# A change to a kernel

A Trainium2 kernel in raw Bass. Each change is traced through the code before it is run; then its result is given, and at the end why.

## The inputs

From the reference program:

~~~python
D_MODEL = 1024
BATCH = 1
SEQ = 256
DEPTH = 2
D_FF = 2816
FFN_HALF = 0.5
DN_HEAD_DIM = 128
DN_HEADS = D_MODEL // 128
DN_WIDTH = DN_HEADS * DN_HEAD_DIM
DN_CONV = 4
DN_CHUNK = 64
SB_HEAD_DIM = 128
SB_HEADS = D_MODEL // 128
SB_WIDTH = SB_HEADS * SB_HEAD_DIM
SB_BLOCK = 128
IN_SIZES = (3 * DN_WIDTH, DN_WIDTH, DN_HEADS, DN_HEADS, SB_WIDTH, SB_WIDTH, SB_WIDTH, D_MODEL, D_MODEL)
N_IN = 4 * DN_WIDTH + 2 * DN_HEADS + 3 * SB_WIDTH + 2 * D_MODEL
RMS_EPS = 1e-6
L2_EPS = 1e-6
HEAD_DIM = 64
MLA_HEADS = 6
MLA_NOPE = 64
MLA_ROPE = 32
MLA_V = 64
MLA_Q_RANK = 256
MLA_KV_RANK = 128
ROPE_THETA = 10000.0
MLA_Q_BLOCK = 128
MOBA_HEADS = 6
MOBA_BLOCK = 256
MOBA_TOPK = 3
MOBA_Q_CHUNK = 32
DIL_PATTERNS = ((128, 1), (512, 4), (2048, 16))
DIL_GROUP_HEADS = 4
DIL_HEADS = DIL_GROUP_HEADS * len(DIL_PATTERNS)
N_ALIBI = DIL_HEADS + MOBA_HEADS
N_BRANCHES = 3
NORM_EPS = 1e-6
NEG_INF = -1e30
MLA_IN = MLA_Q_RANK + MLA_KV_RANK + MLA_ROPE
MLA_OUT = MLA_HEADS * MLA_V
def setup_inputs(seed=0):
    out = dict(first_inputs(seed))
    for name, value in second_inputs(seed + 1).items():
        if name != "x":
            out[name + "_2"] = value
    return out
def setup_inputs(seed=0):
    import zlib
    import numpy as np
    out = dict(_drawn_inputs(seed))
    spreads = {}
    factors = {'ffn1_norm_2': 8.0,
     'mix_norm_2': 8.0,
     'q_norm_2': 8.0,
     'kv_norm_2': 8.0,
     'ffn2_norm_2': 8.0,
     'final_norm_2': 5.171}
    for name, (base, spread) in spreads.items():
        noise = np.random.default_rng([zlib.crc32(name.encode()), seed]).standard_normal(out[name].shape)
        drawn = base * np.exp(spread * noise) if base else spread * noise
        out[name] = jnp.asarray(drawn.astype(out[name].dtype))
    for name, factor in factors.items():
        out[name] = (out[name] * factor).astype(out[name].dtype)
    return out
~~~

## The kernel

This version passes the check below. Parts that the changes do not touch are left out, as marked.

~~~python
from contextlib import ExitStack
import numpy as np
import concourse.bass as bass
from concourse import mybir
F32 = mybir.dt.float32
F32R = mybir.dt.float32r
ACT = mybir.ActivationFunctionType
ALU = mybir.AluOpType
AX = mybir.AxisListType
ds = bass.ds
P = 128
D = 1024
KC = D // P
T = 256
NT = T // P
# ... lines 16 to 23 left out
HEADS = 8
# ... lines 25 to 56 left out
    at, where = 0, {}
# ... lines 58 to 92 left out
        self.base, self.loads, self.items, self.before = base, list(loads), items, before
# ... lines 94 to 121 left out
def build(nc, a, consts_dram, out_dram):
    where = const_table()[1]
    ncol = max(b for _, b in where.values())
    with ExitStack() as ctx:
        top = [(nc.sbuf_base + 63) // 64 * 64]
        def put(name, shape, dt=F32, at=None):
            here = top[0] if at is None else at
            t = nc.alloc_sbuf_tensor_at(name, [P] + shape, dt, offset=here)
            size = 4 * int(np.prod(shape))
            if at is None:
                top[0] = (here + size + 63) // 64 * 64
            assert here + size <= nc.sbuf_usable_end, (name, here + size, nc.sbuf_usable_end)
            return t
# ... lines 135 to 167 left out
        def sem(name):
            return ctx.enter_context(nc.semaphore(name))
# ... lines 170 to 214 left out
        def tok(c):
            return slice(P * c, P * c + P)
# ... lines 217 to 222 left out
        def cols(w, at, n=256):
# ... lines 224 to 226 left out
        def bring(sp, slot, dst, src, free=None):
# ... lines 228 to 288 left out
        def half(n):
            return slice(512 * n, 512 * n + 512)
        def turned_x(order, c):
            t, n = order[c]
            s = slice(4 * n, 4 * n + 4)
# ... lines 294 to 356 left out
        def first_ffn_act(act, p):
# ... lines 358 to 369 left out
            root_act(act, slice(0, NT))
# ... lines 371 to 392 left out
        def to_ffn_act(act, q, p):
# ... lines 394 to 408 left out
            root_act(act, slice(0, NT))
# ... lines 410 to 503 left out
        def ffn_sp(sp, p, f, gain_row, gate_w, gate_at, up_w, up_at, down_w):
            bring_gain(sp, p, gain_row)
            def gate_up(slot, u, h, j):
                dst = raw[slot][:, :].rearrange("p (k s n) -> p k s n", k=4, s=2)
                k = slice(4 * h, 4 * h + 4)
# ... lines 509 to 512 left out
            if f == 0:
                dst = raw[0][:, :].rearrange("p (k s n) -> p k s n", k=4, s=2)
                for k, signal in ((slice(0, 2), s_first), (slice(2, 4), loaded[0])):
# ... lines 516 to 528 left out
        def ffn_pe(pe, p, q, f):
            early = f == 0
            def gate_up(u, h, t, j, slot, first):
# ... lines 532 to 536 left out
                for k in range(4):
                    if early and first and h == 0 and t == 0 and k == 2:
# ... lines 539 to 545 left out
            def both(u, h, j, slot, first=False):
                if early and first and h == 0:
# ... lines 548 to 644 left out
                                         in1=gate_act[:, t, :], op0=ALU.mult, op1=ALU.mult).then_inc(s_hid[t], 1)
            def lo_hidden(u, par):
                dve.wait_ge(s_hhi, f * UNITS + (u + 1))
                dve.tensor_tensor(hid_lo[par][:, :, :], pair[6 + par], hid_hi[par][:, :, :].bitcast(F32),
                                  ALU.subtract).then_inc(s_hlo, 1)
            def unit(u, par, last=False):
                lo(u * 3 + 2, 2)
                hide(u, 0)
                hide(u, 1)
                if not last:
                    lo(u * 3 + 3, 0)
                lo_hidden(u, par)
                if not last:
                    lo(u * 3 + 4, 1)
            lo(3, 0)
            hide(0, 0)
            hide(0, 1)
            lo(4, 1)
            lo_hidden(0, 0)
            with dve.Fori(1, UNITS - 2, 2) as u:
                unit(u, 1)
                unit(u + 1, 0)
            unit(UNITS - 2, 1)
            unit(UNITS - 1, 0, True)
            def update(dve, q, c, order):
                update_dve(dve, q, c, order, p.base + (FFN_ITEMS + START), 0.5)
            return update
        def out_pe(pe, p, j0, ready, count, sizes):
            first = [sum(sizes[:i]) for i in range(len(sizes))]
            last = len(sizes) - 1
            def part(i, kk, t, n):
                slot = (j0 + i) % RING
                hi, lo = slot_view(w_hi[slot], sizes[i], D), slot_view(w_lo[slot], sizes[i], D)
                kc = first[i] + kk
                return product(pe, bank[2 * t + n][:, :], xn_hi[:, kc, tok(t)], xn_lo[:, kc, tok(t)],
                               hi[:, kk, half(n)], lo[:, kk, half(n)], kc == 0, kc == KC - 1, True)
            def item(i):
                pe.wait_ge(s_lo, p.base + (j0 + i + 1 + START))
                pe.wait_ge(ready, count + (first[i] // 2 + 1))
            for i in range(last - 1):
                item(i)
                for kk in range(sizes[i]):
                    for t in range(NT):
                        for n in range(2):
                            mm = part(i, kk, t, n)
                mm.then_inc(s_used, 1)
            def finish(pe, c, order):
                t, n = order[c]
                for i in (last - 1, last):
                    if c == 0:
                        item(i)
                    for kk in range(sizes[i]):
                        mm = part(i, kk, t, n)
                    if c == 3:
                        mm.then_inc(s_used, 1)
                if c < 3:
                    mm.then_inc(s_down, 1)
            return finish
        ob_hi = put("ob_hi", [KC, T], F32R, at=shared + 32768)
        ob_lo = put("ob_lo", [KC, T], F32R, at=shared + 24576)
        kT = put("dn_kT", [HEADS, T], at=shared)
        qT = put("dn_qT", [HEADS, T], at=shared + 8192)
        vT = put("dn_vT", [HEADS, T], at=shared + 16384)
        sq_ = put("sb_qT", [HEADS, T], at=shared + 24576)
        sk_ = put("sb_kT", [HEADS, T], at=shared + 32768)
        sv = put("sb_v", [NT, D], at=shared + 40960)
        zs = put("dn_z", [NT, D], at=shared + 40960)
        zs_first = put("dn_z_first", [NT, 512], at=consts_at + 4 * where["causal"][0])
        gate_b = put("gate_b", [KC, T], at=shared + 49152)
        gate_a = put("gate_a", [KC, T], at=shared)
        conv_acc = [put(f"conv_acc{r}", [2, T], at=shared + 53248 + 2048 * r) for r in range(2)]
        sb_sq = put("sb_squares", [4, P], at=shared + 51200)
        sb_tok = [put(f"sb_tokens{r}", [NT, 256], at=shared + 49152 + 4096 * r) for r in range(2)]
        Mi = put("l_t", [NT, HEADS, P], at=shared + 57344)
        At = put("attn_t", [NT, HEADS, P], at=shared + 65536)
        early = shared + 73728
        De = [put(f"decay{r}", [4, P], at=early + 2048 * r) for r in range(2)]
        egb = put("decay_rows", [4, P], at=early + 4096)
        gt = [put(f"log_rows{r}", [4, P], at=early + 6144 + 2048 * r) for r in range(2)]
        kq_sq = put("kq_squares", [4, P], at=early + 10240)
# ... lines 725 to 731 stand in the diff
        st1 = put("state1", [HEADS, P], at=shared + 61440)
        coupled = qT[:, :, 0:P]
        w1 = qT[:, :, 0:P]
        o_sq = [put(f"o_sq{c}", [HEADS, P], at=shared + 16384 + 4096 * c) for c in range(NT)]
        oa_hi = put("oa_hi", [KC, T], F32R, at=shared + 24576)
        oa_lo = put("oa_lo", [KC, T], F32R, at=shared + 32768)
        sticks = [put("stick0", [2, 384], at=gain_at), put("stick1", [2, 384], at=shared + 86016)]
        small_at = shared + 89088
        small = {}
        for name, n in (("u", 16), ("absu", 16), ("softp", 16), ("graw", 8), ("gcum", 8), ("key", 8),
                        ("lnss", 8), ("ninv", 8), ("negc", 8), ("kend", 8), ("ssk", 8), ("ssq", 8), ("sso", 8),
                        ("rso", 8), ("alog_e", 8), ("egc", 8)):
            small[name] = put("sm_" + name, [2, n], at=small_at)
            small_at += 8 * n
        sb_ss = put("sb_sums", [4], at=small_at)
        sb_root = put("sb_root", [4], at=small_at + 32)
        sb_rn = put("sb_rnorm", [4], at=small_at + 64)
        ba_rows = put("ba_rows", [T], at=small_at + 128)
        assert small_at + 128 + 1024 <= nc.sbuf_usable_end - 256
        l_dram = nc.dram_tensor("l_t_scratch", [P, NT * HEADS, P], F32, kind="Internal").ap()
        t_dram = nc.dram_tensor("inv_scratch", [P, NT * HEADS, 64], F32, kind="Internal").ap()
        u_dram = nc.dram_tensor("inv_t_scratch", [P, NT * HEADS, P], F32, kind="Internal").ap()
        s_read = sem("proj_read_act")
        s_readv = sem("proj_read_dve")
        s_tap = sem("conv_first_tap")
        s_conv = sem("conv_done")
        s_silu = sem("conv_silu")
        s_kqt = sem("kq_turned")
        s_ksq = sem("kq_squares")
        s_kss = sem("kq_sums")
        s_sm_d = sem("gates_dve")
        s_sm_a = sem("gates_act")
        s_sm_p = sem("gates_pe")
        s_bat = sem("ba_turned")
        s_gt = sem("log_rows")
        s_gb = sem("rows_spread")
        s_dm = sem("decay_logs")
        s_De = sem("decays")
        s_egb = sem("row_decays")
        s_kkq = sem("kk_kq")
        s_la = sem("l_and_attention")
        s_qd = sem("q_decayed")
        s_vt = sem("v_turned")
        s_r = sem("rhs_ready")
        s_zero = sem("scratch_zeroed")
        s_ld = sem("l_stored")
        s_blk = sem("blocks_loaded")
# ... lines 779 to 784 stand in the diff
        s_osq = sem("o_squares")
        s_oss = sem("o_sums")
        s_oroot = sem("o_root")
        s_on = sem("o_normed")
        s_oat = sem("o_turned")
        s_oalo = sem("oa_lower")
        s_sbsq = sem("sb_squares")
        s_sbss = sem("sb_sums")
        s_sbroot = sem("sb_root")
        s_sbt = sem("sb_turned")
        s_sbr = sem("sb_ready")
        s_z = sem("stick_scores")
        s_ln = sem("stick_logs")
        s_sp = sem("stick_softplus")
        s_R = sem("stick_sums")
        s_w = sem("stick_weights")
        s_pv = sem("stick_out")
        s_obhi = sem("ob_upper")
        s_oblo = sem("ob_lower")
        s_gsig = sem("gate_b_ready")
        s_mg = sem("merged_ready")
        s_mhi = sem("merged_upper")
        s_mlo = sem("merged_lower")
        N1 = len(MIX1)
        KINDS1 = [k for k, _ in MIX1]
        BY_DVE, BY_CONV = ("sbq", "sbk", "b"), ("k", "q", "v")
        READ_DVE = sum(k in BY_DVE for k in KINDS1[:-1])
        READ_ACT = N1 - 1 - READ_DVE - 12
        K0, BA0, Q0, V0 = (KINDS1.index(k) for k in ("k", "ba", "q", "v"))
        GB0, B0, GA0 = (KINDS1.index(k) for k in ("gb", "b", "ga"))
        SBQ, SBK, SBV, Z = ([j for j, k in enumerate(KINDS1) if k == kind] for kind in ("sbq", "sbk", "sbv", "z"))
        SPREAD0, PRODUCT0, VTURN0 = 13, 14, 14
        LEVEL0 = 28
        LATE = 27
        KQ_BANK = (7, 5)
        L5A, L5B, L6A, K0T, L6B, W0, S1, KS, W1, OUT = range(1, 11)
        X5_A, X6_A, W0_A, S1_A, W1_A = range(1, 6)
        U5_D, K0_D, U6_D, R1_D = range(1, 5)
        def read_by(j):
            if KINDS1[j] in BY_DVE:
                return s_readv, READ_DVE, sum(k in BY_DVE for k in KINDS1[:j + 1])
            if KINDS1[j] in BY_CONV:
                return s_conv, 12, sum(k in BY_CONV for k in KINDS1[:j + 1])
            return s_read, READ_ACT, sum(k not in BY_DVE + BY_CONV for k in KINDS1[:j + 1])
        def wait_read(engine, l, j):
            signal, per_layer, count = read_by(j)
            engine.wait_ge(signal, l * per_layer + count)
        def bring_phase(sp, p, parts, before=None):
            for j, (kind, arg) in enumerate(p.items):
                free = p.freed(j)
                if before is not None:
                    before(j)
                for dst, src in parts(kind, arg, raw[j % RING]):
                    bring(sp, j % RING, dst, src, free)
                    free = None
        def out_rows(w, slot, kc, n):
            return [(slot_view(slot, n, D), rows(w)[:, kc:kc + n, :])]
        def mixer1_sp(sp, pm, po, l):
            bring_gain(sp, pm, a["mix_norm"][l])
            def parts(kind, at, slot):
                if kind == "out":
                    return out_rows(a["w_out"][l], slot, at, 2)
                if kind == "out_half":
                    return out_rows(a["w_out"][l], slot, at, 1)
                n = 16 if kind == "ba" else 256
                w = {"a": "w_branch_a", "b": "w_branch_b"}.get(kind, "w_in")
                return [(slot_view(slot, KC, n), cols(a[w][l], at, n))]
            def before(j):
                if j == PRODUCT0 + 7:
                    store_l(sp, l, 0)
                if j == PRODUCT0 + 9:
                    store_l(sp, l, 1)
                    load_blocks(sp, l)
                if j == LEVEL0 + 3:
                    store_inverses(sp, l)
                if j == LEVEL0 + 4:
                    load_inverses(sp, l)
            bring_phase(sp, pm, parts, before)
            bring_phase(sp, po, parts)
        def store_l(sp, l, G):
            sp.wait_ge(s_la, l * 4 + (2 * G + 2))
            g = slice(4 * G, 4 * G + 4)
            sp.dma_start(l_dram.rearrange("p (c h) n -> p c h n", c=NT)[:, :, g, :], Mi[:, :, g, :]).then_inc(s_ld, 16)
        def load_blocks(sp, l):
            sp.wait_ge(s_ld, 32 * l + 32)
            sp.wait_ge(s_qd, l * 2 + 2)
            for b in range(4):
                s = slice(32 * b, 32 * b + 32)
# ... lines 873 to 891 stand in the diff
            for j in range(2, N1):
                kind, slot = KINDS1[j], j % RING
                if kind == "a":
                    by_tiles(pe, pm, j, pair[4], oa_hi, oa_lo, s_oalo, l * 4)
                    continue
                wait_read(pe, l, j - 2)
                if j == B0:
                    pe.wait_ge(s_oblo, l * 8 + 8)
                pe.wait_ge(s_lo, pm.base + (j + 1 + START))
                if kind == "ba":
                    mm = features(pe, slot, pair[j % 2][0:16, :, :], xn_hi, xn_lo, n=16, m=16)
                elif kind in ("sbq", "sbk", "sbv", "z"):
                    mm = tokens(pe, slot, pair[j % 2], xn_hi, xn_lo)
                elif kind == "b":
                    mm = features(pe, slot, pair[j % 2], ob_hi, ob_lo)
                else:
                    mm = features(pe, slot, pair[j % 2], xn_hi, xn_lo)
                mm.then_inc(s_used, 1)
                if 2 <= j - K0 <= 5:
                    turn_kq_pe(pe, l, j - K0 - 2)
                if 2 <= j - Q0 <= 5:
                    turn_kq_pe(pe, l, 4 + j - Q0 - 2)
                if j == K0:
                    turn_ba_pe(pe, l)
                if j == K0 + 9:
                    delta_gates_pe(pe, l)
                if 0 <= j - SPREAD0 < 4:
                    spread_pe(pe, l, j - SPREAD0)
                if 0 <= j - VTURN0 < 4:
                    turn_v_pe(pe, l, j - VTURN0)
                if 0 <= j - PRODUCT0 < 4:
                    products_pe(pe, l, j - PRODUCT0)
                for r in range(4):
                    if j == SBK[r] + 5:
                        stick_out_pe(pe, l, r)
                    if j == SBK[r] + 4:
                        stick_sums_pe(pe, l, r)
                    if j == SBK[r] + 2:
                        stick_scores_pe(pe, l, r)
                    if j == SBQ[r] + 1:
                        turn_sb_pe(pe, l, 2 * r)
                    if j == SBK[r] + 1:
                        turn_sb_pe(pe, l, 2 * r + 1)
                if j >= LEVEL0:
                    delta_pe(pe, l, j - LEVEL0)
            return out1_pe(pe, po, l)
        def turn_kq_pe(pe, l, n):
            src = (kT, qT)[n // 4]
            i = n % 4
            pe.wait_ge(s_silu, l * 12 + (n + 1))
            if n >= 2:
                pe.wait_ge(s_ksq, l * 8 + n - 1)
            for c in range(NT):
                for h in range(2):
                    mm = pe.transpose(b4[KQ_BANK[n % 2]][:, 2 * c + h, :], src[:, 2 * i + h, tok(c)], ident)
            mm.then_inc(s_kqt, 1)
        def turn_ba_pe(pe, l):
            wait_read(pe, l, BA0)
            for c in range(NT):
                mm = pe.transpose(bank[6][:, 64 + 16 * c:80 + 16 * c], ba_rows[0:16, tok(c)], ident[0:16, 0:16])
            mm.then_inc(s_bat, 1)
        def delta_gates_pe(pe, l):
            pe.wait_ge(s_sm_d, l * 3 + 2)
            g = small["graw"][:, :, :]
            pe.matmul(bank[6][:, 0:16], C["triu"], g, start=True, stop=True)
            pe.matmul(bank[6][:, 16:32], ones, g, start=True, stop=True).then_inc(s_sm_p, 1)
        def spread_pe(pe, l, p):
            pe.wait_ge(s_gt, l * 4 + (p + 1))
            if p:
                pe.wait_ge(s_dm, l * 4 + p)
            if p == 2:
                pe.wait_ge(s_egb, l * 2 + 1)
            pe.matmul(b4[2], ones, gt[p % 2][:, :, :], start=True, stop=True).then_inc(s_gb, 1)
        def key_products(p, i):
            return bank[(5, 7)[i] if p == 1 else 3 + i][:, :].rearrange("p (h a n) -> p h a n", h=2, a=2)
        def products_pe(pe, l, p):
            G, c = p // 2, p % 2
            pe.wait_ge(s_silu, l * 12 + (6 if G == 0 else 8))
            if p == 1:
                pe.wait_ge(s_ksq, l * 8 + 8)
            else:
                pe.wait_ge(s_la, l * 4 + (0, 0, 1, 3)[p])
            for h in range(4):
                kc = kT[:, 4 * G + h, tok(c)]
                o = key_products(p, h // 2)[:, h % 2]
                pe.matmul(o[:, 0, :], kc, kc, start=True, stop=True)
                mm = pe.matmul(o[:, 1, :], kc, qT[:, 4 * G + h, tok(c)], start=True, stop=True)
            mm.then_inc(s_kkq, 1)
        def turn_v_pe(pe, l, i):
            pe.wait_ge(s_silu, l * 12 + (8 + i + 1))
            if i:
                pe.wait_ge(s_r, l * 4 + i)
            else:
                pe.wait_ge(s_sm_d, l * 3 + 3)
            for h in range(2):
                for c in range(NT):
                    mm = pe.transpose(b4[6][:, 2 * h + c, :], vT[:, 2 * i + h, tok(c)], ident)
            mm.then_inc(s_vt, 1)
        def turn_sb_pe(pe, l, n):
            pe.wait_ge(s_readv, l * READ_DVE + (n + 1))
            if n:
                pe.wait_ge(s_sbr, l * 8 + n)
            else:
                pe.wait_ge(s_la, l * 4 + 2)
            for h in range(2):
                for t in range(NT):
                    mm = pe.transpose(b4[5][:, 2 * h + t, :], sb_tok[n % 2][:, t, P * h:P * h + P], ident)
            mm.then_inc(s_sbt, 1)
        def stick_bank(r, i):
            return bank[(6, 3)[r % 2] + i]
        def stick_scores_pe(pe, l, r):
            pe.wait_ge(s_sbr, l * 8 + (2 * r + 2))
            if r < 2:
                pe.wait_ge((s_r, s_la)[r], l * 4 + 4)
            else:
                pe.wait_ge(s_oblo, l * 8 + (2 * r - 2))
            for i in range(2):
                h, b = 2 * r + i, stick_bank(r, i)
                pe.matmul(b[:, 0:256], sk_[:, h, 0:P], sq_[:, h, :], start=True, stop=False, skip_group_check=True)
                pe.matmul(b[:, 256:384], sk_[:, h, P:T], sq_[:, h, P:T], start=False, stop=False,
                          skip_group_check=True).then_inc(s_z, 1)
        def stick_sums_pe(pe, l, r):
            for i in range(2):
                b, w = stick_bank(r, i), sticks[r % 2][:, i, :]
                pe.wait_ge(s_sp, l * 8 + (2 * r + i + 1))
                for out, m, src in ((slice(0, 256), "neg_tri", w[:, 0:256]),
                                    (slice(128, 256), "neg_ones", w[:, 256:384]),
                                    (slice(256, 384), "neg_tri", w[:, 256:384]),
                                    (slice(0, 128), "ident", C["sb_neg"][:, 0:P]),
                                    (slice(256, 384), "ident", C["sb_neg"][:, 0:P])):
                    mm = pe.matmul(b[:, out], C[m], src, start=False, stop=(m == "ident"), skip_group_check=True)
                mm.then_inc(s_R, 1)
        def stick_out_pe(pe, l, r):
            wait_read(pe, l, SBV[r])
            for i in range(2):
                h, b, w = 2 * r + i, stick_bank(r, i), sticks[r % 2][:, i, :]
                pe.wait_ge(s_w, l * 8 + (h + 1))
                v = sv[:, :, P * h:P * h + P]
                pe.matmul(b[:, 0:256], v[:, 0, :], w[:, 0:256], start=True, stop=False, skip_group_check=True)
                pe.matmul(b[:, 128:256], v[:, 1, :], w[:, 256:384], start=False, stop=True,
                          skip_group_check=True).then_inc(s_pv, 1)
        def small_blocks(b, m):
            return bank[b][:, :].rearrange("p (c h n) -> p c h n", c=512 // (HEADS * m), h=HEADS)
        def delta_pe(pe, l, step):
            a0, d0 = l * 5, l * 4
            every = [(c, h) for c in range(NT) for h in range(HEADS)]
            def eight(banks, lhs, rhs, start=True, stop=True):
                for h in range(HEADS):
# ... lines 1040 to 1046 stand in the diff
                        mm = pe.matmul(out[b + 32:b + 64, c, h, :], Mi[b:b + 32, c, h, b + 32:b + 64],
                                       Ti[b:b + 32, c, h, 0:32], start=True, stop=True)
# ... lines 1049 to 1054 stand in the diff
                    pe.matmul(out[32:64, c, h, :], Ui[32:64, c, h, 32:64], x5[32:64], start=True, stop=True)
                    for b in (0, 64):
                        mm = pe.matmul(out[b:b + 32, c, h, :], x5[b + 32:b + 64], Ui[b + 32:b + 64, c, h, b + 32:b + 64],
                                       start=True, stop=True)
                mm.then_inc(s_dnp, 1)
            if step == 2:
                pe.wait_ge(s_dnd, d0 + U5_D)
                pe.wait_ge(s_oblo, l * 8 + 6)
                for c, h in every:
                    mm = pe.matmul(small_blocks(6 + c, 64)[64:128, 0, h, :], Mi[0:64, c, h, 64:128], Ti[0:64, c, h, :],
                                   start=True, stop=True)
                mm.then_inc(s_dnp, 1)
                for h in range(HEADS):
                    mm = pe.transpose(b4[(2, 5)[h // 4]][:, h % 4, :], kT[:, h, tok(0)], ident)
                mm.then_inc(s_dnp, 1)
            if step == 3:
                pe.wait_ge(s_dna, a0 + X6_A)
                pe.wait_ge(s_oblo, l * 8 + 8)
                for c, h in every:
                    mm = pe.matmul(small_blocks(3 + c, 64)[0:64, 0, h, :], coupled[64:128, h, 64 * c:64 * c + 64],
                                   Ui[64:128, c, h, 64:128], start=True, stop=True)
                mm.then_inc(s_dnp, 1)
            if step == 4:
                pe.wait_ge(s_dnd, d0 + U6_D)
                pe.wait_ge(s_r, l * 4 + 4)
                eight((6, 7), lambda h: Ui[:, 0, h, :], lambda h: vT[:, h, tok(0)]).then_inc(s_dnp, 1)
            if step == 5:
                pe.wait_ge(s_dna, a0 + W0_A)
                eight((2, 5), lambda h: kT[:, h, tok(0)], lambda h: w0[:, h, :]).then_inc(s_dnp, 1)
            if step == 6:
                pe.wait_ge(s_dna, a0 + S1_A)
                eight((3, 4), lambda h: kT[:, h, tok(1)], lambda h: st1[:, h, :]).then_inc(s_dnp, 1)
            if step == 7:
                pe.wait_ge(s_dnd, d0 + R1_D)
                eight((6, 7), lambda h: Ui[:, 1, h, :], lambda h: vT[:, h, tok(1)]).then_inc(s_dnp, 1)
            if step == 8:
                eight((2, 5), lambda h: At[:, 0, h, :], lambda h: w0[:, h, :])
                pe.wait_ge(s_qd, l * 2 + 2)
                pe.wait_ge(s_dna, a0 + W1_A)
                for h in range(HEADS):
                    o = b4[(3, 4)[h // 4]][:, h % 4, :]
                    pe.matmul(o, qT[:, h, tok(1)], st1[:, h, :], start=True, stop=False)
                    mm = pe.matmul(o, At[:, 1, h, :], w1[:, h, :], start=False, stop=True)
                mm.then_inc(s_dnp, 1)
            if step == 11:
                for g in range(2):
                    pe.wait_ge(s_on, l * 2 + (g + 1))
                    for h in range(4 * g, 4 * g + 4):
                        for c in range(NT):
                            mm = pe.transpose(b4[(6, 7, 2, 3)[h // 2]][:, 2 * (h % 2) + c, :],
                                              (zs_first if h < 4 else zs)[:, c, P * h:P * h + P], ident)
                    mm.then_inc(s_oat, 1)
        def out1_pe(pe, po, l):
            for i in range(1, 4):
                pe.wait_ge(s_lo, po.base + (i + START))
                features(pe, (i - 1) % RING, pair[4 + i], oa_hi, oa_lo).then_inc(s_used, 1)
            wait_read(pe, l, GA0 + 3)
            return out_pe(pe, po, 3, s_mlo, l * 4, (2, 2, 1, 1, 1, 1))
        def mixer1_act(act, pm, po, q, l):
            act.wait_ge(s_rest, 16 * n_rest)
            if l == 0:
                act.dma_start(u_dram, zeros[:, :].bitcast(F32).unsqueeze(1).to_broadcast([P, NT * HEADS, P])
                              ).then_inc(s_zero, 16)
                act.dma_start(t_dram, zeros[:, 0:64].bitcast(F32).unsqueeze(1).to_broadcast([P, NT * HEADS, 64])
                              ).then_inc(s_zero, 16)
            def silu(j):
                act.wait_ge(s_conv, l * 12 + (j + 1))
                act.activation((kT, qT, vT)[j // 4][:, 2 * (j % 4):2 * (j % 4) + 2, :], conv_acc[j % 2][:, :, :],
                               ACT.Silu).then_inc(s_silu, 1)
            for j, (kind, arg) in enumerate(pm.items):
                if 3 <= j - K0 <= 6:
                    kq_squares_act(act, l, j - K0 - 3)
                if 3 <= j - Q0 <= 6:
                    kq_squares_act(act, l, 4 + j - Q0 - 3)
                if j == K0 + 7:
                    delta_gates_act(act, l)
                if j == K0 + 13:
                    delta_decays_act(act, l)
                if j - SPREAD0 - 1 in (1, 3):
                    row_decays_act(act, l, (j - SPREAD0 - 1) // 2)
# ... lines 1135 to 1387 left out
        def l_and_attention_dve(dve, l, p):
# ... lines 1389 to 1391 left out
            for i in range(2):
                o, h, d = key_products(p, i), slice(4 * G + 2 * i, 4 * G + 2 * i + 2), De[p % 2][:, 2 * i:2 * i + 2, :]
# ... lines 1394 to 1437 left out
        def delta_dve(dve, l, step):
            def wait_pe(n):
                dve.wait_ge(s_dnp, l * 10 + n)
            if step == 1:
# ... lines 1442 to 1444 left out
                dve.tensor_scalar(Ui[0:32, :, :, 32:64], out[0:32], -1.0, None, ALU.mult)
                dve.tensor_scalar(Ui[64:96, :, :, 96:128], out[64:96], -1.0, None, ALU.mult).then_inc(s_dnd, 1)
# ... lines 1447 to 1452 left out
            if step == 3:
                wait_pe(L6B)
                for c in range(NT):
                    ins = dve.tensor_scalar(Ui[0:64, c, :, 64:128], small_blocks(3 + c, 64)[0:64, 0], -1.0, None,
# ... lines 1457 to 1487 left out
            if step == 11:
                out_gain = vecs[0][:, l, V_DN_OUT:V_DN_OUT + 1]
                for i in range(4):
                    dve.wait_ge(s_oat, l * 2 + (i // 2 + 1))
                    src, s = pair[(6, 7, 2, 3)[i]], slice(2 * i, 2 * i + 2)
# ... lines 1493 to 1497 left out
        def out1_dve(dve, pm, po, l):
            split_lo(dve, po, 2)
            for i in range(4):
                s = slice(2 * i, 2 * i + 2)
# ... lines 1502 to 1532 left out
        def solve_pool(pool, l):
            n = 64
            pool.wait_ge(s_blk, 64 * l + 64)
            flat = Xd[0:n, :, :].rearrange("p i c -> p (i c)")
# ... lines 1537 to 1540 left out
            for j in range(31):
                m, k = 31 - j, j + 1
                t = outer[0:n, 0:m * k].rearrange("p (i c) -> p i c", i=m)
                below = Xd[0:n, j + 1:32, 0:k]
                pool.tensor_tensor(t, Ed[0:n, j, j + 1:32].unsqueeze(2).to_broadcast([n, m, k]),
                                   Xd[0:n, j, 0:k].unsqueeze(1).to_broadcast([n, m, k]), ALU.mult)
# ... lines 1547 to 1550 left out
            ins.then_inc(s_solve, 1)
            pool.drain()
            pool.tensor_copy(XdT[0:n, :, :], Xd[0:n, :, :].rearrange("p i c -> p c i")).then_inc(s_solve, 1)
# ... lines 1554 to 1565 left out
        S = put("scores", [3, 384], at=shared + 79872)
# ... lines 1567 to 1698 left out
        def max_dve(dve, l, n):
# ... lines 1700 to 1709 left out
            dve.tensor_reduce(nmax[:, 0:1], cut(slice(0, P)), axis, ALU.max, negate=True)
            dve.tensor_reduce(nmax[:, 1:2], cut(slice(P, 384)), axis, ALU.max, negate=True).then_inc(s_B, 1)
# ... lines 1712 to 1755 left out
        def project2(pe, kind, slot, half):
# ... lines 1757 to 1759 left out
            for kc in range(KC):
                if kind in ("mv", "mv2", "dv"):
                    tk = slice(P * half, P * half + P)
# ... lines 1763 to 1769 left out
        def up_pe(pe, l):
# ... lines 1771 to 1792 left out
            for t in range(NT):
                pe.wait_ge(s_upr, l * 8 + (t + 2))
                w = [x_[slot][:, 1152:1920].rearrange("p (h n) -> p h n", h=6)[:, :, 64:128] for x_ in (w_hi, w_lo)]
                tk = slice(P * t, P * t + P)
# ... lines 1797 to 1919 left out
        def out2_act(act, po, l):
# ... lines 1921 to 1924 left out
            for j in range(6):
                split_hi(act, po, j + 3)
                if j < 4:
                    s = slice(2 * j, 2 * j + 2)
                    act.wait_ge(s2_mg, l * 4 + (j + 1))
                    act.activation(xn_hi[:, s, :], merged2[:, s, :], ACT.Copy).then_inc(s2_mhi, 1)
        def out2_dve(dve, po, l):
            split_lo(dve, po, 1)
            split_lo(dve, po, 2)
            for j in range(4):
                s = slice(2 * j, 2 * j + 2)
# ... lines 1936 to 1976 left out
        def bring_small(sp):
# ... lines 1978 to 1986 left out
            rest = slice(P, where["causal"][0])
# ... lines 1988 to 2109 left out
~~~

## The check

Each version is built for the chip and then run in the instruction-level simulator with its race detector on. The run must end, and the outputs must be finite and agree with the reference within bounds. A version can fail by a data race, a semaphore race, a deadlock, NaN or inf, wrong values, a read of memory that it has not written, or a refusal by the build. The simulator fills memory that was never written with NaN and refuses most reads of bytes that still belong to an earlier tile.

## Change 1, to the kernel above

~~~diff
--- before.py
+++ after.py
@@ -725,7 +725,7 @@
         Ed = put("diag_blocks", [32, 32], at=early)
         Xd = put("diag_inverse", [32, 32], at=early + 4096)
         outer = put("outer", [32 * 32], at=early + 8192)
-        XdT = put("diag_inverse_t", [32, 32], at=early)
+        XdT = put("diag_inverse_t", [32, 32], at=early + 8192)
         Ti = put("inv", [NT, HEADS, 64], at=early)
         Ui = put("inv_t", [NT, HEADS, P], at=early + 4096)
         w0 = put("w0", [HEADS, P], at=shared + 57344)
@@ -779,6 +779,8 @@
         s_solve = sem("blocks_solved")
         s_ind = sem("block_inverses_stored")
         s_inv = sem("block_inverses_loaded")
+        s_indt = sem("turned_inverses_stored")
+        s_invt = sem("turned_inverses_loaded")
         s_dnp = sem("delta_pe")
         s_dna = sem("delta_act")
         s_dnd = sem("delta_dve")
@@ -873,19 +875,21 @@
                 sp.dma_start(Ed[16 * b:16 * b + 16, :, :],
                              l_dram[s, :, s].rearrange("j s i -> s j i")).then_inc(s_blk, 16)
         def store_inverses(sp, l):
+            sp.wait_ge(s_zero, 32)
+            sp.wait_ge(s_solve, l * 2 + 1)
+            for b in range(3):
+                s, x_ = slice(32 * b, 32 * b + 32), slice(16 * b, 16 * b + 16)
+                at = 32 * (b % 2)
+                sp.dma_start(t_dram[s, :, at:at + 32].rearrange("i s j -> s i j"), Xd[x_, :, :]).then_inc(s_ind, 16)
             sp.wait_ge(s_solve, l * 2 + 2)
-            sp.wait_ge(s_zero, 32)
             for b in range(4):
                 s, x_ = slice(32 * b, 32 * b + 32), slice(16 * b, 16 * b + 16)
-                if b < 3:
-                    at = 32 * (b % 2)
-                    sp.dma_start(t_dram[s, :, at:at + 32].rearrange("i s j -> s i j"),
-                                 Xd[x_, :, :]).then_inc(s_ind, 16)
-                sp.dma_start(u_dram[s, :, s].rearrange("j s i -> s j i"), XdT[x_, :, :]).then_inc(s_ind, 16)
+                sp.dma_start(u_dram[s, :, s].rearrange("j s i -> s j i"), XdT[x_, :, :]).then_inc(s_indt, 16)
         def load_inverses(sp, l):
-            sp.wait_ge(s_ind, 112 * l + 112)
+            sp.wait_ge(s_ind, 48 * l + 48)
             sp.dma_start(Ti[:, :, :, :].rearrange("p c h n -> p (c h) n"), t_dram).then_inc(s_inv, 16)
-            sp.dma_start(Ui[:, :, :, :].rearrange("p c h n -> p (c h) n"), u_dram).then_inc(s_inv, 16)
+            sp.wait_ge(s_indt, 64 * l + 64)
+            sp.dma_start(Ui[:, :, :, :].rearrange("p c h n -> p (c h) n"), u_dram).then_inc(s_invt, 16)
         def mixer1_pe(pe, pm, po, q, l):
             pe.wait_ge(s_rest, 16 * n_rest)
             first_tokens(pe, pm, q)
@@ -1040,7 +1044,7 @@
                     mm = pe.matmul(b4[banks[h // 4]][:, h % 4, :], lhs(h), rhs(h), start=start, stop=stop)
                 return mm
             if step == 0:
-                pe.wait_ge(s_inv, 32 * l + 32)
+                pe.wait_ge(s_inv, 16 * l + 16)
                 out = small_blocks(2, 32)
                 for c, h in every:
                     for b in (0, 64):
@@ -1049,6 +1053,7 @@
                 mm.then_inc(s_dnp, 1)
             if step == 1:
                 pe.wait_ge(s_dna, a0 + X5_A)
+                pe.wait_ge(s_invt, 16 * l + 16)
                 out = small_blocks(5, 32)
                 for c, h in every:
                     x5 = coupled[:, h, 64 * c:64 * c + 32]
~~~

### Trace

1. The hunks in order.
   - `XdT` moves from `early` to `early + 8192`: SBUF bytes only.
   - Two semaphores, `s_indt` and `s_invt`, are added.
   - `store_inverses` sends three `Xd` pieces to `t_dram` after `s_solve >= 2l+1`, then four `XdT` pieces to `u_dram` after `2l+2`. The stores increment `s_ind` (48 per layer) and `s_indt` (64 per layer). The `s_zero` wait moves to the front.
   - `load_inverses` waits for 48 per layer before `Ti` and for 64 per layer before `Ui`, which now signals `s_invt`.
   - `delta_pe` step 0 waits for `s_inv >= 16l+16`.
   - `delta_pe` step 1 gains `s_invt >= 16l+16`.

2. Bytes relative to `early`. `Ed` is 32·32·4 = 4096 bytes at 0..4096, `Xd` 4096..8192, `outer` 8192..12288. `XdT` is now 8192..12288. `Ti` is 2·8·64·4 = 4096 bytes at 0..4096. `Ui` is 2·8·128·4 = 8192 bytes at 4096..12288. So `Ti` covers only `Ed`, while `Ui` covers `Xd` and the new `XdT`. Total space does not grow.

3. Can the Pool copy into `XdT` meet a live read of `outer`? The copy follows `ins.then_inc(s_solve, 1)` and `pool.drain()`. The last use of `outer` is inside the j loop, before that drain. The Trainium skill warns that Pool cores are not ordered on each other's partitions, yet `Xd[0:n]` and `XdT[0:n]` both keep partition p on partition p, so each core meets only its own rows. Source 4096..8192 and destination 8192..12288 are disjoint.

4. `outer` was used only up to m·k elements, at most 16·16 = 256, which is 1024 bytes. `XdT` writes the full 4096 bytes, so the Pool newly writes 9216..12288. Who else lives there? `gt[1]` is at 8192..10240 and `kq_sq` at 10240..12288. The Pool starts at `s_blk >= 64l+64`, from `load_blocks`, which waits for `s_ld >= 32l+32` and `s_qd >= 2l+2`. Store G=1 needs `s_la >= 4l+4`.
   - `gt[1]` is read by `spread_pe` at p = 1 and 3. Its `s_gb` feeds the log and decay chain to `De`, and `l_and_attention_dve` reads `De[p % 2]` before `s_la`. The printed ends of that chain hold; its middle is left out.
   - `kq_sq` is written by `kq_squares_act`. `products_pe` at p = 1 waits for all eight `s_ksq`. The reader of the squares is left out; likely its sums are all taken before `s_la` and `s_qd`.
   Nothing printed lets either buffer be live when the solve begins.

5. Early `Xd` store. For l=0 SP waits for `s_solve >= 1`, attached to the last `ins` of the solve. Is `Xd` final there? The only later Pool instruction shown is the copy, which reads `Xd`. The diagonal solve writes `Xd` in the loop, with lines 1547 to 1550 (the update) left out. The last update depends on the preceding product and rows, and the signal is attached to it. The DMA read of `Xd` and the Pool read of `Xd` can overlap harmlessly, as `XdT` is elsewhere. Layer 1 uses 3 and 4 in the same way.

6. Store values. b = 0, 1, 2 write `t_dram` partitions 0..32, 32..64, 64..96 at columns 0, 32, 0: three increments, 48. b = 0..3 write `u_dram` diagonal blocks: four increments, 64. Before, the sum was 112 = 48+64, so no store is missing. The zero fills of both scratch tensors complete at `s_zero` = 32, and that wait precedes every store.

7. `Ti` load: SP has already waited for `s_solve >= 2l+2` in `store_inverses`, so the Pool is finished with `Ed`. `s_ind >= 48` shows all `t_dram` pieces landed; by the Trainium skill's DMA page only the full increment counts, and 48 is exactly the total of the three. For l=1, 96 is the total of six, with the first three complete before the last three were issued.

8. `Ui` load overwrites `Xd` and `XdT`. The `Xd` DMA reads end by `s_ind >= 48l+48`, the Pool read by `s_solve >= 2l+2`, the `XdT` reads by `s_indt >= 64l+64`. The last also orders `u_dram` writes before the load. The `Ti` load may still be in flight beside it, but it touches 0..4096 and `t_dram` only.

9. PE step 0. Does it read `Ui`, whose load may be pending? The printed matmul takes `Mi[b:b + 32, ...]` and `Ti[b:b + 32, c, h, 0:32]` only. `s_inv` now receives one 16 per layer, so 16 and 32 are reachable. Waiting for the old 32 would have hung; the line is changed.

10. PE step 1 reads `Ui[32:64, ...]` and `Ui[b + 32:b + 64, ...]` after `s_invt >= 16l+16`, placed before its matmuls. Steps 2 to 7 follow in the same queue. The DVE writes `Ui[0:32, :, :, 32:64]` at its step 1. The opening lines are left out, but `out` there has the shape of PE step 1's result, and `wait_pe` is the tool. With the PE's wait on `s_invt` before `L5B`, that write lies behind the `Ui` load. ACT's X5 step needs only `L5A` and writes `coupled`, outside `Ui`.

11. Is there a cycle? SP at item `LEVEL0 + 3` waits for the Pool, which waits for `s_blk` issued at `PRODUCT0 + 9` = 23, earlier in SP's queue. The splitting of `Xd` and `XdT` waits adds no wait later than the old one. `s_invt` is issued at item 32, beside `s_inv`. PE step 1 is item j = 29, and step 0, item 28, already depended on loads issued from SP's item 32, ring prefetch distance permitting. The same SP item supplies both, so the reach does not grow.

12. Layer reuse. Layer 1's `t_dram` store needs `s_solve >= 3`, which needs layer 1 blocks, stored from `Mi` computed after PE consumed layer 0's `s_inv` and `s_invt`. Hence layer 0 loads of both scratch tensors are finished, and no layer 1 increment can satisfy a layer 0 wait.

13. Weighing: the riskiest new access is the Pool's full `XdT` write over `gt[1]` and `kq_sq`, closed by `sp.wait_ge(s_qd, l * 2 + 2)` together with `s_la` behind `s_ld`. The early `Xd` store is closed by the `ins` signal. What remains open is hidden lines only. The forecast is a pass.

Verdict before the run: it passes the check (chance of passing: 90 in 100).

### Result

The version passed the check. It also gave the right result on a Trainium2 chip.

## Why change 1 passed

A near version failed with a data race:

~~~text
RaceCondition: Single-core race (core 0)
WRITE(inv_112) without proper synchronization with prior op READ(diag_inverse_t_111) that updates turned_inverses_stored to 16, but this WRITE only waited on turned_inverses_stored >= 0. Both are SDMA packets (numbered per (queue, engine) ring, over the whole run, in the order their producers registered them): prior is packets on HWDGE queue of SP (qSPDynamicHW) engines 0,1,2,3,4,5,6,7,8,9,10,11,12,13,14,15 (#111 on engine 0); current is packets on HWDGE queue of SP (qSPDynamicHW) engines 0,1,2,3,4,5,6,7,8,9,10,11,12,13,14,15 (#116 on engine 0): the two DMAs spray these bytes over their engine [cut]
[cut]
~~~

From that version to this one:

~~~diff
--- before.py
+++ after.py
@@ -726,5 +726,5 @@
         Xd = put("diag_inverse", [32, 32], at=early + 4096)
         outer = put("outer", [32 * 32], at=early + 8192)
-        XdT = put("diag_inverse_t", [32, 32], at=early)
+        XdT = put("diag_inverse_t", [32, 32], at=early + 8192)
         Ti = put("inv", [NT, HEADS, 64], at=early)
         Ui = put("inv_t", [NT, HEADS, P], at=early + 4096)
~~~

The split lets the `Ti` load leave after `sp.wait_ge(s_ind, 48 * l + 48)`, which counts only the three `Xd` stores. The four `XdT` stores, counted by `s_indt`, may still be reading SBUF. `Ti` fills `early`..`early + 4096`, so nothing those stores read may lie there.

The line that keeps this true is `XdT = put("diag_inverse_t", [32, 32], at=early + 8192)`. `XdT` then ends at `early + 12288`, under `Ui` alone (4096..12288). The `Ui` load is issued after `sp.wait_ge(s_indt, 64 * l + 64)`, the full count of all four stores (4 · 16).

The near version kept `at=early`, the bytes of `Ti`. Its message names exactly this pair: the write `inv_112` against the read `diag_inverse_t_111`, with the writer having waited on `turned_inverses_stored >= 0`. Both DMAs sit on the SP queue. The Trainium skill's DMA page says that one queue does not order two DMAs and that only the full completion increment shows the data landed. In the kernel before the change, `sp.wait_ge(s_ind, 112 * l + 112)` covered all seven stores before either load, so `XdT` at `early` was safe there.

The new place reuses the bytes of `outer`, whose last use comes before `pool.drain()` and the copy into `XdT`.

The trace in hindsight. The layout in step 2, with steps 7 and 8, decided it: `Ti` covers 0..4096, `XdT` lies under `Ui`, and the `Ui` load follows the full 64 on `s_indt`. The trace did not say that `XdT` at its old address would race with the `Ti` load, which is what the near run shows.

The recounts hold: 48 + 64 = 112, at most 16 · 16 products in `outer`, and the solve's blocks requested at item 14 + 9 = 23.

Steps 4, 5, 10 and 11 leaned on left-out lines: the reader of `kq_sq`, the solve's update, the DVE's wait before its `Ui` write, and the ring distance. The pass settles these for the checked run, the wider Pool write over `gt[1]` and `kq_sq` included; the chip run gave the right result.

To carry over. When one semaphore over several stores is split so that a load can leave earlier, list the SBUF bytes that load overwrites and check that every store still reading them is counted by the wait that remains in front of it.
